# A change to a kernel

A Trainium2 kernel in Tile. Each change is traced through the code before it is run; then its result is given, and at the end why.

## The inputs

From the reference program:

~~~python
D_MODEL = 1024
BATCH = 1
SEQ = 256
DEPTH = 2
CHUNK = 64
N_META = 16
CONV_WIDTH = 31
POOL_WINDOWS = (2, 4, 8, 16)
N_POOL_GROUPS = len(POOL_WINDOWS)
POOL_GROUP = D_MODEL // N_POOL_GROUPS
D_FF = 2816
N_EXPERTS = 8
TOP_K = 2
D_FF_EXPERT = 3584
N_MIX_A = (DEPTH + 1) // 2
N_MIX_B = DEPTH // 2
N_DENSE = (DEPTH + 1) // 2
N_MOE = DEPTH // 2
RMS_EPS = 1e-6
LN_EPS = 1e-5
kernel_name = "hybrid_conv_pool_moe_encoder"
_drawn_inputs = setup_inputs
def setup_inputs(seed: int = 0) -> dict:
    key = jax.random.key(seed)
    ks = iter(jax.random.split(key, 32))
    D = D_MODEL
    def nrm(shape, fan_in):
        return jax.random.normal(next(ks), shape, jnp.float32) * (fan_in ** -0.5)
    def gain(shape):
        return 1.0 + 0.05 * jax.random.normal(next(ks), shape, jnp.float32)
    def bias(shape):
        return 0.02 * jax.random.normal(next(ks), shape, jnp.float32)
    return {
        "x": jax.random.normal(next(ks), (BATCH, SEQ, D), jnp.float32),
        "meta_tokens": jax.random.normal(next(ks), (N_META, D), jnp.float32),
        "conv_w_pw1": nrm((N_MIX_A, D, 2 * D), D),
        "conv_b_pw1": bias((N_MIX_A, 2 * D)),
        "conv_w_dw": nrm((N_MIX_A, CONV_WIDTH, D), CONV_WIDTH),
        "conv_b_dw": bias((N_MIX_A, D)),
        "conv_ln_g": gain((N_MIX_A, D)),
        "conv_ln_b": bias((N_MIX_A, D)),
        "conv_w_pw2": nrm((N_MIX_A, D, D), D),
        "conv_b_pw2": bias((N_MIX_A, D)),
        "pool_w_group": nrm((N_MIX_B, N_POOL_GROUPS, POOL_GROUP, POOL_GROUP), POOL_GROUP),
        "pool_scale": gain((N_MIX_B, D)),
        "ffn_w_gate": nrm((N_DENSE, D, D_FF), D),
        "ffn_w_up": nrm((N_DENSE, D, D_FF), D),
        "ffn_w_down": nrm((N_DENSE, D_FF, D), D_FF),
        "moe_w_router": nrm((N_MOE, D, N_EXPERTS), D),
        "moe_w_gate": nrm((N_MOE, N_EXPERTS, D, D_FF_EXPERT), D),
        "moe_w_up": nrm((N_MOE, N_EXPERTS, D, D_FF_EXPERT), D),
        "moe_w_down": nrm((N_MOE, N_EXPERTS, D_FF_EXPERT, D), D_FF_EXPERT),
        "mix_norm_g": gain((DEPTH, D)),
        "ffn_norm_g": gain((DEPTH, D)),
        "final_norm_g": gain((D,)),
    }
def setup_inputs(seed=0):
    import zlib
    import numpy as np
    out = dict(_drawn_inputs(seed))
    spreads = {}
    factors = {'conv_ln_b': 3.159}
    for name, (base, spread) in spreads.items():
        noise = np.random.default_rng([zlib.crc32(name.encode()), seed]).standard_normal(out[name].shape)
        drawn = base * np.exp(spread * noise) if base else spread * noise
        out[name] = __import__('jax').numpy.asarray(drawn.astype(out[name].dtype))
    for name, factor in factors.items():
        out[name] = (out[name] * factor).astype(out[name].dtype)
    return out
~~~

## The kernel

This version passes the check below. Parts that the changes do not touch are left out, as marked.

~~~python
import numpy as np
import concourse.bass as bass
import concourse.tile as tile
from concourse import mybir
F32 = mybir.dt.float32
F32R = mybir.dt.float32r
BF16 = mybir.dt.bfloat16
I32 = mybir.dt.int32
U32 = mybir.dt.uint32
AF = mybir.ActivationFunctionType
OP = mybir.AluOpType
PSUM = bass.MemoryType.PSUM
D = 1024
SEQ = 256
META = 16
T = SEQ + META
KC = D // 128
# ... lines 18 to 21 left out
NE = 8
# ... lines 23 to 26 left out
LN_EPS = 1e-5
RAW, RAW_BUFS, MORE_RAW = 2048, 10, (3, 2)
UNIT, W_BUFS = 1024, 4
FIRST_AHEAD, NORM_AFTER, INTERLEAVED = 3, 3, 4
WARM = [18, 18, 16, 14, 20, 48, 106]
PE_TAPS = ((4, 14), (5, TAPS), (6, TAPS), (7, TAPS))
# ... lines 33 to 39 stand in the diff
POOL_AFTER = (2, 4, 6, 7)
COLS = {}
_o = 0
for _n, _w in (("b_pw1", 16), ("w_dw", KC * TAPS), ("b_dw", KC), ("ln_g", KC), ("ln_b", KC),
               ("b_pw2", KC), ("mix_g0", KC), ("mix_g1", KC), ("ffn_g0", KC), ("ffn_g1", KC),
               ("pool_scale", KC), ("w_router", KC * NE)):
    COLS[_n] = slice(_o, _o + _w)
    _o += _w
NSMALL = _o
class Weights:
    def __init__(self, nc, raw_pool, hi_pool, lo_pool, tiles):
        self.nc, self.raw_pool, self.hi_pool, self.lo_pool = nc, raw_pool, hi_pool, lo_pool
        self.tiles, self.units = tiles, []
        for i, (_, sizes, *plain) in enumerate(tiles):
            s = 0
            for j, n in enumerate(sizes):
                self.units.append((i, s, n, j in (plain[0] if plain else ())))
# ... lines 57 to 63 stand in the diff
            self.held = pool
            return
        src, sizes, *_ = self.tiles[self.loaded]
        src = src() if callable(src) else src
        pool = pool or self.raw_pool
        t = pool.tile([128, RAW], F32, name="raw")
        s = 0
        if self.loaded == len(self.tiles) - 1:
            parts = [(n, None) for n in sizes]
        for n, behind in parts or [(sum(sizes), None)]:
            self.nc.sync.dma_start(t[:, s:s + n], src[:, s:s + n])
            if behind:
                behind()
            s += n
        self.raw[self.loaded], self.home[self.loaded] = t, pool
        self.loaded += 1
    def hi(self, upto=None):
        end = len(self.units) if upto is None else min(upto, len(self.units))
        while self.n_hi < end:
            i, s, n, plain = self.units[self.n_hi]
            if not plain and self.room >= self.ahead:
                break
            self.room += not plain
            if plain:
                self.done[self.n_hi] = (self.raw[i][:, s:s + n],)
            else:
                hi = self.hi_pool.tile([128, UNIT], F32R, name="w_hi")
                lo = self.lo_pool.tile([128, UNIT], F32R, name="w_lo")
                self.nc.scalar.copy(hi[:, :n], self.raw[i][:, s:s + n])
                self.done[self.n_hi] = (hi[:, :n], lo[:, :n])
            self.n_hi += 1
    def first(self, n_units, width):
        for j in range(n_units):
# ... lines 97 to 100 left out
            for c in range(0, n, width):
                yield self.raw[i][:, s + c:s + c + width], hi[:, c:c + width], lo[:, c:c + width]
        self.n_hi = self.n_lo = self.room = n_units
        del self.raw[0]
        self.load(self.home[0])
    def lo(self):
        while self.n_lo < self.n_hi:
            i, s, n, plain = self.units[self.n_lo]
            if not plain:
                hi, lo = self.done[self.n_lo]
                self.nc.vector.tensor_sub(lo, self.raw[i][:, s:s + n], hi.bitcast(F32))
            self.n_lo += 1
            if not plain:
                self.read(i)
    def read(self, i):
# ... lines 116 to 122 stand in the diff
            self.load(p)
    def scratch(self):
        return self.held.tile([128, RAW], F32, name="raw")
    def next(self):
        self.used += 1
        assert self.used <= self.n_lo
        return self.done.pop(self.used - 1)
    def release(self, n=1):
        for _ in range(n):
            i, *_, plain = self.units[self.freed]
            self.freed += 1
            if plain:
                self.read(i)
            else:
                self.room -= 1
        self.hi()
def body(tc, xT, w_pw1, w_pw2, w_gu, w_dn, w_pool, m_gate, m_up, m_down, small, moe_g,
# ... lines 140 to 143 left out
    PE, ACT, DVE, POOL = nc.tensor, nc.scalar, nc.vector, nc.gpsimd
    ctx = ExitStack()
    def pool(stack, name, bufs=1, **kw):
        return stack.enter_context(tc.tile_pool(name=name, bufs=bufs, reuse_waits="tile", **kw))
    ctx.enter_context(tc.manual_schedule())
    consts = pool(ctx, "consts")
    raw_pool = pool(ctx, "raw", RAW_BUFS)
    hi_pool = pool(ctx, "whi", W_BUFS)
    lo_pool = pool(ctx, "wlo", W_BUFS)
# ... lines 153 to 166 left out
    tiles = []
# ... lines 168 to 183 left out
    expert_at = {}
# ... lines 185 to 197 left out
    W = Weights(nc, raw_pool, hi_pool, lo_pool, tiles)
    load_x(0)
    W.load(parts=[(256, lambda k=k: load_x(k)) for k in (2, 4, 6)] +
           [(256, None), (512, None), (512, None)])
    W.load(parts=[(1024, None)] * 2)
# ... lines 203 to 205 left out
    POOL.iota(diff, pattern=[[1, SEQ]], base=0, channel_multiplier=-1,
              allow_small_or_imprecise_dtypes=True)
    diff_m = dconsts.tile([META, META], F32)
    POOL.iota(diff_m, pattern=[[1, META]], base=META, channel_multiplier=-1,
              allow_small_or_imprecise_dtypes=True)
    slots = consts.tile([128, 128], F32)
    POOL.iota(slots, pattern=[[1, 128]], base=1, channel_multiplier=0,
              allow_small_or_imprecise_dtypes=True)
# ... lines 214 to 226 left out
    ident = iw[0][:, :128]
# ... lines 228 to 233 left out
    twice = consts.tile([128, SMALL_CAP], F32)
# ... lines 235 to 237 left out
    g1 = consts.tile([128, KC], F32)
    def table(func):
        ACT.activation(spare, eps[:, 0:1], func)
    def rsqrt(dst, ms, e, scratch, n, p=128, beside=None):
        ev = RMS_EPS if e == 0 else LN_EPS
        s = scratch.tile([p, n], F32, name="rs_s", bufs=1)
        ACT.activation(s, ms, AF.Sqrt, bias=eps[:p, e:e + 1])
        if beside:
            beside()
        r0 = scratch.tile([p, n], F32, name="rs_r", bufs=1)
        DVE.reciprocal(r0, s)
        t1 = scratch.tile([p, n], F32, name="rs_t", bufs=1)
        DVE.scalar_tensor_tensor(t1, r0, -0.5, r0, op0=OP.mult, op1=OP.mult)
        DVE.scalar_tensor_tensor(t1, ms, ev, t1, op0=OP.add, op1=OP.mult)
        DVE.scalar_tensor_tensor(dst, t1, 1.5, r0, op0=OP.add, op1=OP.mult)
# ... lines 253 to 256 left out
        PE.matmul(ps, lhsT=w[0], rhs=x[0], start=first, stop=False)
        PE.matmul(ps, lhsT=w[0], rhs=x[1], start=False, stop=False)
        PE.matmul(ps, lhsT=w[1], rhs=x[0], start=False, stop=last)
# ... lines 260 to 274 left out
        ps = psum.tile([128, T], F32, name="mm")
# ... lines 276 to 283 left out
    def square(src, **kw):
        sq = tmp.tile([128, T], F32, name="sq", bufs=3)
# ... lines 286 to 293 left out
        PE.matmul(ps, lhsT=mean, rhs=x, start=(n == 0), stop=(n == KC - 1))
    with ExitStack() as cs:
# ... lines 296 to 305 left out
        for (raw, hi, lo), k in zip(W.first(2, 256), range(0, 2 * KC, 2)):
# ... lines 307 to 363 left out
        waiting, n_glu = [], [0]
        def evacuate(ps):
            waiting.append(ps)
# ... lines 367 to 387 left out
        W.ahead = FIRST_AHEAD
# ... lines 389 to 414 left out
        while diags:
# ... lines 416 to 436 left out
            if ABOUT in done and not cm:
                cm.append(pstat.tile([128, T], F32, name="cm"))
# ... lines 439 to 480 left out
        ws = [blocks(W.next(), KC) for _ in range(4)]
# ... lines 482 to 518 left out
    with ExitStack() as cs:
# ... lines 520 to 549 left out
        def pool_products(g, between=None):
            wh, wl = blocks(W.next(), 2)
            ps = [ppool.tile([128, 256], F32, name="pt") for _ in range(2)]
            ps.append(ppool.tile([META, 256], F32, name="pm", bufs=1))
# ... lines 554 to 563 left out
        for s in range(2):
# ... lines 565 to 571 left out
            for m in range(KC):
# ... lines 573 to 585 left out
                if s == 1:
                    g = col("mix_g1", m)
                    if last:
                        sq = square(h[:, m])
# ... lines 590 to 605 left out
        scratch = psum.tile([128, T], F32, name="mm")[:, :128]
# ... lines 607 to 610 left out
        yh, yl = (t.rearrange("p k t -> p (k t)")[:, :2 * D].rearrange("p (b d) -> p b d", b=2)
                  for t in (xh, xl))
        def weigh(g, src):
            d = slice(g * 256, g * 256 + 256)
            for b in range(2):
                r, hi, lo = rst[:, b:b + 1], yh[:, b, d], yl[:, b, d]
                ACT.activation(hi, src[b], AF.Copy, scale=r)
                DVE.scalar_tensor_tensor(lo, src[b], r, hi.bitcast(F32), op0=OP.mult,
                                         op1=OP.subtract)
# ... lines 620 to 629 left out
    xth = res.tile([128, 2, D], F32R, name="xth", bufs=1)
    xtl = res.tile([128, 2, D], F32R, name="xtl", bufs=1)
    rc = res.tile([128, 2, NE], F32, name="rc")
    posm = res.tile([128, 2, NE], F32, name="posm")
    posq = res.tile([128, 2, NE], F32, name="posq")
    rcq = res.tile([128, 2, NE, 3], F32, name="rcq")
    facts = res.tile([128, NE, 3], F32, name="facts")
    at = res.tile([128, NE], I32, name="at")
# ... lines 638 to 641 left out
    ids_i = res.tile([128, NE - 1], I32, name="ids_i")
    cnt_i = res.tile([128, 1], I32, name="cnt_i")
    rt = pool(ctx, "rt")
    with ExitStack() as cs:
# ... lines 646 to 689 left out
        def token_squares(i):
            src = feature_part(i)[0]
            to = src if i < 2 else feature_part(1)[0]
# ... lines 693 to 733 left out
        for t in range(2):
            ps = pp[:, t * NE:t * NE + NE]
            PE.matmul(ps, lhsT=upto, rhs=sel[:, t], start=True, stop=(t == 0))
            if t:
                PE.matmul(ps, lhsT=ones, rhs=sel[:, 0], start=False, stop=True)
        DVE.tensor_mul(posm, pp[:, :2 * NE].rearrange("p (t e) -> p t e", t=2), sel)
        token_squares(1)
        pc = tr[0][:, 0, 512 - NE:]
        for t in range(2):
            PE.matmul(pc, lhsT=ones, rhs=sel[:, t], start=(t == 0), stop=(t == 1))
# ... lines 744 to 749 left out
    def factors_of_tokens(beside):
# ... lines 751 to 753 left out
        DVE.tensor_scalar(mst, mst, 1.0 / D, None, op0=OP.mult)
        rsqrt(rst, mst, 0, rt, 2, beside=beside)
# ... lines 756 to 758 left out
        DVE.tensor_mul(dl, dl, rst)
        ACT.activation(ex, dl, AF.Exp)
    n_rest = NE - 1
    X = mybir.AxisListType.X
    def squares_of(scratch, i, n):
        t = scratch[:, 64 + 64 * i:64 + 64 * i + n * n_rest ** 2]
# ... lines 765 to 771 stand in the diff
        DVE.tensor_tensor(cmp, key[:, None, 1:].to_broadcast(shape),
                          key[:, 1:, None].to_broadcast(shape), op=OP.is_ge)
        DVE.reduce_sum(place, cmp, axis=X)
        DVE.memset(place_of[:, 0:1], 0.0)
        DVE.tensor_copy(place_of[:, 1:], place)
        DVE.tensor_tensor(hot, place[:, None, :].to_broadcast(shape),
                          slots[:, :n_rest, None].to_broadcast(shape), op=OP.is_equal)
# ... lines 779 to 784 stand in the diff
                          op0=OP.add)
        DVE.reduce_max(most, counts, axis=X)
        DVE.tensor_copy(cnt_i, most)
    def by_place(dst, src, scratch):
        shape = [128, 2, n_rest, n_rest]
        hot, t = squares_of(scratch, 0, 1), squares_of(scratch, 1, 2)
        DVE.tensor_tensor(t, src[:, :, None, 1:].to_broadcast(shape), hot.to_broadcast(shape),
                          op=OP.mult)
        DVE.reduce_sum(dst[:, :, 1:], t, axis=X)
        DVE.tensor_copy(dst[:, :, 0:1], src[:, :, 0:1])
    def of_tokens():
        for t in range(2):
            DVE.tensor_copy(rcq[:, t, :, 0], rst[:, t:t + 1].to_broadcast([128, NE]))
            DVE.tensor_copy(rcq[:, t, :, 1], token[:, t:t + 1].to_broadcast([128, NE]))
    wt = rt.tile([128, 2, 2], F32, name="wt")
    def weights_of_tokens(scratch):
        den = rt.tile([128, 2], F32, name="den")
        DVE.tensor_scalar(den, ex, 1.0, None, op0=OP.add)
        DVE.reciprocal(wt[:, :, 0], den)
        DVE.tensor_mul(wt[:, :, 1], wt[:, :, 0], ex)
        for t in range(2):
            DVE.tensor_scalar(rc[:, t], oh[:, t, 0], wt[:, t, 0:1], None, op0=OP.mult)
            DVE.scalar_tensor_tensor(rc[:, t], oh[:, t, 1], wt[:, t, 1:2], rc[:, t],
                                     op0=OP.mult, op1=OP.add)
        by_place(rcq[:, :, :, 2], rc, scratch)
    def rows_of_tokens(scratch):
        small, room = (scratch[:, i * NE:(i + 1) * NE] for i in range(2))
        has, row = (scratch[:, 32 + 16 * i:48 + 16 * i].rearrange("p (t e) -> p t e", t=2)
                    for i in range(2))
        t4, t4b = (scratch[:, 64 + 32 * i:96 + 32 * i].rearrange("p (t k e) -> p t k e", t=2, k=2)
                   for i in range(2))
        r4, m4 = (scratch[:, 128 + 4 * i:132 + 4 * i].rearrange("p (t k) -> p t k", t=2)
                  for i in range(2))
        s2, s4 = [128, 2, NE], [128, 2, 2, NE]
        DVE.tensor_scalar(small, place_of, float(BIG), None, op0=OP.is_ge)
        DVE.tensor_scalar(room, small, float(SMALL_CAP - CAP), float(CAP), op0=OP.mult, op1=OP.add)
        DVE.tensor_tensor(has, posm, room[:, None].to_broadcast(s2), op=OP.is_le)
        DVE.tensor_tensor(room, room, place_of, op=OP.mult)
        DVE.scalar_tensor_tensor(room, small, float(BIG * (CAP - SMALL_CAP) - CAP), room,
                                 op0=OP.mult, op1=OP.add)
        DVE.scalar_tensor_tensor(row, posm, -1.0, room[:, None].to_broadcast(s2),
                                 op0=OP.add, op1=OP.add)
        DVE.tensor_scalar(small, place_of, float(BIG - 1), None, op0=OP.not_equal)
        DVE.tensor_tensor(has, has, small[:, None].to_broadcast(s2), op=OP.mult)
        DVE.tensor_tensor(t4, oh, has[:, :, None].to_broadcast(s4), op=OP.mult)
        DVE.reduce_sum(m4, t4, axis=X)
        DVE.tensor_tensor(t4b, t4, row[:, :, None].to_broadcast(s4), op=OP.mult)
        DVE.reduce_sum(r4, t4b, axis=X)
        DVE.tensor_copy(rows_at, r4)
        DVE.tensor_mul(share, wt, m4)
    dense.close()
# ... lines 836 to 843 stand in the diff
            if width < 128:
                to = to.rearrange("p (a s) -> p a s", s=width)
                slot = slot[:, None].to_broadcast([128, 128 // width, width])
            if base:
                DVE.tensor_scalar(to, slot, float(base), own, op0=OP.add, op1=OP.is_equal)
            else:
                DVE.tensor_scalar(to, slot, own, None, op0=OP.is_equal)
    def gathered(ps, P, kk, width):
        for i in range(2):
            n = 0
            for x in (xth, xtl):
                for t in range(2):
                    PE.matmul(ps[:, i * width:(i + 1) * width],
# ... lines 857 to 862 stand in the diff
            PE.transpose(ps[:, i * n:(i + 1) * n], rows[:n, (kk + i) * 128:(kk + i + 1) * 128],
                         ident[:n, :n])
        src = ps[:, :2 * n].rearrange("p (i n) -> p i n", i=2)
        ACT.copy(x[:, :, :n], src)
        if not plain:
            DVE.tensor_sub(x[:, :, n:], src, x[:, :, :n].bitcast(F32))
    class Expert:
        def __init__(self, q, ws, pm):
            self.q, self.ws, self.pm, self.small = q, ws, pm, q >= BIG
            self.of, self.width = ("s", SMALL_CAP) if self.small else ("b", CAP)
            self.r, self.c = facts[:, q, 0:1], facts[:, q, 2:3]
            self.x = {}
        def tile(self, shape, dtype, name, bufs=1):
            return self.ws.tile(shape, dtype, name=name + self.of, bufs=bufs)
        def chunk(self, kk):
            n = self.width
            plain = kk == PLAIN_AT and not self.small
            self.x[kk] = self.tile(*(([128, 2, n], F32) if plain else ([128, 2, 2 * n], F32R)),
                                   "x%d" % kk)
            return self.x[kk], plain
        def assign(self, pos):
            self.P = self.ws.tile([128, 2, 128], F32R, name="P", bufs=2)
            assign(self.P, self.q, 0, self.width, pos)
        def features(self, kk, bank):
            x, plain = self.chunk(kk)
            n = self.width
            gathered(bank, self.P, kk, n)
            for i in range(2):
                g, src = g1[:, kk + i:kk + i + 1], bank[:, i * n:(i + 1) * n]
                ACT.activation(x[:, i, :n], src, AF.Copy, scale=g)
            if not plain:
                for i in range(2):
# ... lines 895 to 913 stand in the diff
        def factored_sums(self):
            self.sums = self.tile([128, SMALL_CAP], F32, "sums")
            DVE.tensor_scalar(self.sums, twice, self.r, None, op0=OP.mult)
        def back(self):
            ps = self.pm.tile([128, 512], F32, name="m")
            for t in range(2):
                PE.transpose(ps[:, t * 128:(t + 1) * 128], self.P[:, t].bitcast(F32), ident)
            last_PT.append(self.tile([128, 256], F32R, "PT"))
            ACT.copy(last_PT[0], ps[:, :256])
    last_PT, own_rows, fetched_rows = [], [], []
    dram = pool(ctx, "rows", space=bass.MemoryType.DRAM)
    x_rows = dram.tile([SEQ, D], F32, name="x_rows")
    y_rows = dram.tile([(BIG - 1) * CAP + (NE - BIG) * SMALL_CAP, D], F32, name="y_rows")
    def keep_rows(py, q, small):
        to, n = own_rows[q % 2], SMALL_CAP if small else CAP
        start = (BIG - 1) * CAP + (q - BIG) * n if small else q * n
        def keep(s):
            dst = to[:n, s * 512:(s + 1) * 512]
# ... lines 932 to 934 left out
        return [lambda: keep(0), lambda: keep(1), lambda: None,
                lambda: nc.scalar.dma_start(y_rows[start:start + n], to[:n])]
    def scatter(py, c, PT, pm, ws):
        y = {}
        def weigh(s, names=("yh", "yl")):
            yh, yl = y[s] = [ws.tile([128, 512], F32R, name=n, bufs=1) for n in names]
            ACT.activation(yh, py[s], AF.Copy, scale=c)
            DVE.scalar_tensor_tensor(yl, py[s], c, yh.bitcast(F32), op0=OP.mult,
                                     op1=OP.subtract)
        def rows(ps, s, ts=(0, 1)):
# ... lines 945 to 949 left out
    with ExitStack() as cs:
        ws = pool(cs, "mw", 2)
        pm = pool(cs, "mpm", 2, space=PSUM)
# ... lines 953 to 955 left out
        side = []
# ... lines 957 to 965 left out
        def project(ps, x, small, mid=None, behind=()):
# ... lines 967 to 999 left out
        def flip_small(gu, e):
            n = SMALL_CAP
            ps = pm.tile([128, 512], F32, name="m")
            for a, t in enumerate(gu):
                for j in range(4):
                    c = (a * 4 + j) * n
                    PE.matmul(ps[:, c:c + n], lhsT=t[:, j * 128:(j + 1) * 128], rhs=e.sums,
                              start=True, stop=True)
            v = ws.tile([128, 4 * n], F32, name="v", tag="ut", bufs=1)
            ACT.activation(v, ps[:, :4 * n], AF.Silu)
            DVE.tensor_mul(v, ps[:, 4 * n:], v)
            t = ws.tile([128, 4, 2 * n], F32R, name="hs", tag="hh", bufs=1)
            split(t[:, :, :n], t[:, :, n:], v.rearrange("p (j c) -> p j c", j=4))
            return t
        def down(py, hT, small, f, mid=None):
            for i in range(8):
                s, j = divmod(i, 4)
                if j % 2 == 0:
                    wh, wl = blocks(W.next(), 2)
                a, *b = [hT[:, j]] if small else flipped(hT, j)
                ps = py[s]
                first, last = f == 0 and j == 0, f == FT - 1 and j == 3
                PE.matmul(ps, lhsT=a, rhs=wh[:, j % 2], start=first, stop=False)
                if b:
                    PE.matmul(ps, lhsT=b[0], rhs=wh[:, j % 2], start=False, stop=False)
                PE.matmul(ps, lhsT=a, rhs=wl[:, j % 2], start=False, stop=last)
                if j % 2:
# ... lines 1027 to 1043 stand in the diff
            def products(ps, xs, src, first, last):
                t = w[:, n_w[0] % 2]
                n_w[0] += 1
                nc.sync.dma_start(t, src)
                for i, a in enumerate(xs):
                    PE.matmul(ps, lhsT=a, rhs=t, start=first and i == 0,
                              stop=last and i == len(xs) - 1)
# ... lines 1051 to 1072 stand in the diff
                        DVE.scalar_tensor_tensor(ht, pu, cr[:, 0:1], ht, op0=OP.mult, op1=OP.mult)
                        flip(ht, hT)
                        for s in range(2):
                            for j in range(4):
                                products(py[s], [t.bitcast(F32) for t in flipped(hT, j)],
                                         tile_of(m_down, q, f, s)[:, j * 512:(j + 1) * 512],
                                         f == 0 and j == 0, f == FT - 1 and j == 3)
                    ps = pm.tile([128, 512], F32, name="m")
                    for t in range(2):
                        PE.transpose(ps[:, t * 128:(t + 1) * 128], P[:, t].bitcast(F32), ident)
# ... lines 1083 to 1094 stand in the diff
        def all_features():
            token_lo(2)
            banks = [p.tile([128, 512], F32, name=n) for p, n in (
                (pm, "m"), (pm, "m"), (pg_pool, "pg"), (pu_pool, "pu"))]
            for kk, bank in zip((0, 6, 2, 4), banks):
                experts[0].features(kk, bank)
# ... lines 1101 to 1133 stand in the diff
            if last:
                W.ahead = LAST_AHEAD
# ... lines 1136 to 1150 stand in the diff
                        tile = res.tile([128, 2, D], F32, name="rows", tag=tag, bufs=1)
# ... lines 1152 to 1161 stand in the diff
                    kept[t, k] = (fetched_rows, own_rows)[k][t]
                    POOL.indirect_dma_start(
                        out=kept[t, k], out_offset=None, in_=y_rows[:, :],
                        in_offset=bass.IndirectOffsetOnAxis(ap=rows_at[:, t, k:k + 1], axis=0))
                def add_kept(t, k):
                    DVE.scalar_tensor_tensor(yacc[:, t], kept[t, k], share[:, t, k:k + 1],
                                             yacc[:, t], op0=OP.mult, op1=OP.add)
                assert not side
                for t in range(2):
                    for k in range(2):
# ... lines 1172 to 1181 stand in the diff
                new = experts[after_of[n_step]]
                behind = [lambda kk=kk, new=new: new.fetched(kk) for kk in range(0, KC, 2)]
            pg = pg_pool.tile([128, 512], F32, name="pg")
            hT = []
            def turn():
                if prev:
                    t, p = prev[0], prev[1]
                    hT.append(flip_small(t, p) if p.small else flip(t, flip_tiles()))
            project(pg, e.x, e.small, turn)
            W.release()
            if e.small:
                ht = [ws.tile([128, 512], F32, name=n, bufs=1) for n in ("ht", "ut")]
                ACT.copy(ht[0], pg)
                if f == 0:
                    e.factored_sums()
            else:
                ht = ws.tile([128, 512], F32, name="ht", bufs=1)
                ACT.activation(ht, pg, AF.Silu, scale=e.r)
            W.lo()
            pu = pu_pool.tile([128, 512], F32, name="pu")
            behind = project(pu, e.x, e.small, None, behind)
            W.release()
            if e.small:
                ACT.copy(ht[1], pu)
            else:
                DVE.scalar_tensor_tensor(ht, pu, e.r, ht, op0=OP.mult, op1=OP.mult)
            W.lo()
            for piece in behind:
                piece()
            if prev:
                _, p, pf = prev
                if pf == 0:
                    py_of[p.of] = sums(p.of)
                py = py_of[p.of]
                if last:
                    last_T = [[t[:, i] for i in range(2)] for t in [
                        ws.tile([128, 2, 256], F32R, name="last_T", tag="x%db" % k, bufs=1)
                        for k in (0, 2)]]
                down(py, hT[0], p.small, pf, (lambda: flip(ht, last_T)) if last else None)
                if pf == FT - 1:
                    side[:0] = keep_rows(py, p.q, p.small)
            prev = ht, e, f
        assert not side
        weigh, rows = scatter(py, experts[BIG - 1].c, last_PT[0], pm, ws)
        sq = ws.tile([128, 2, 2], F32, name="sq", bufs=1)
        r = ws.tile([128, 2], F32, name="r", bufs=1)
        junk = ws.tile([128, 512], F32, name="junk", tag="ht", bufs=1)
        cols = [slice(s * 512, s * 512 + 512) for s in range(2)]
        sums_of = {}
        def put(s):
            sums_of[s] = [p.tile([128, 512], F32, name=n)
                          for p, n in (((pg_pool, "pg"), (pu_pool, "pu")),
                                       ((py_pool, "pys0"), (py_pool, "pys1")))[s]]
            rows(sums_of[s], s)
        def add(s, t):
            y = yacc[:, t, cols[s]]
            DVE.tensor_add(y, sums_of[s][t], y)
# ... lines 1239 to 1247 stand in the diff
                    table(AF.Sqrt)
                wh, wl = blocks(W.next(), 2)
                x = [flipped(last_T, j + i) for i in range(2)]
                for i in range(2):
                    for p in range(2):
                        PE.matmul(py[s], lhsT=x[i][p], rhs=wh[:, i], start=False, stop=False)
                if s and j:
                    put(0)
                for i in range(2):
                    PE.matmul(py[s], lhsT=x[i][0], rhs=wl[:, i], start=False,
                              stop=j == 2 and i == 1)
                beside()
            if s:
                add(0, 0)
                add(0, 1)
# ... lines 1263 to 1285 stand in the diff
    chunks = lambda a: c(a.reshape(-1, 128).T)
    x = np.concatenate([i["meta_tokens"], i["x"][0]], axis=0)
    a = {}
    a["xT"] = c(x.reshape(T, KC, 128).transpose(2, 1, 0))
    w = i["conv_w_pw1"][0].reshape(KC, 128, 2, KC, 128)
# ... lines 1291 to 1293 left out
    w = np.stack([i["ffn_w_gate"][0], i["ffn_w_up"][0]], axis=1).reshape(KC, 128, 2, FC, 128)
# ... lines 1295 to 1312 left out
    a["small"] = c(np.concatenate([parts[n] for n in COLS], axis=1))
    a["moe_g"] = c(i["ffn_norm_g"][1])
# ... lines 1315 to 1328 left out
~~~

## The check

Each version is built for the chip and then run in the instruction-level simulator with its race detector on. The run must end, and the outputs must be finite and agree with the reference within bounds. A version can fail by a data race, a semaphore race, a deadlock, NaN or inf, wrong values, a read of memory that it has not written, or a refusal by the build. The simulator fills memory that was never written with NaN and refuses most reads of bytes that still belong to an earlier tile. Tile gives a tile its slot at its first write; tiles of one tag take their slots in the order in which the code first writes them, while other ready work may be reordered; a deadlock over slots is found when the kernel is built. The race detector takes semaphore waits and drains, with what follows from them, as order. Queue order serves between TensorE's matmuls and transposes, except in the row-tile case below; on another engine it does not order a compute instruction's write after an earlier compute instruction's read, whatever the distance. It also counts as data races, when nothing orders them, two engines on one PSUM bank and 32-partition quadrant, reads included; two matmuls from different row tiles of one tiling mode into one bank and quadrant; and two Pool instructions in which different Q7 cores both read or both write the same 16 partitions, the cores being counted from each operand's start partition. A wait on an engine's compute instruction covers its earlier compute instructions. Most reads of SBUF or PSUM bytes last written under another tensor's name are refused, padding included.

## Change 1, to the kernel above

~~~diff
--- before.py
+++ after.py
@@ -33,7 +33,7 @@
 DG, SOONER, SUMS_LAG = 8, 12, 2
 ABOUT = 5
 LINE = 16
-ALONE, SUMS_FROM, QUIET = 6, 3, 3
+ALONE, IDS_AT, COUNT_AT, SUMS_FROM, QUIET = 6, 1, 2, 4, 3
 PLAIN_AT = 6
 BIG, CAP, SMALL_CAP = 5, 128, 64
 LAST_AHEAD, LAST_FLIP, LAST_TABLE = 3, 3, (0, 2)
@@ -57,7 +57,7 @@
                 s += n
         self.left = [len(sizes) for _, sizes, *_ in tiles]
         self.raw, self.home, self.done, self.ahead = {}, {}, {}, W_BUFS
-        self.held, self.room = None, 0
+        self.held, self.once, self.room = None, None, 0
         self.loaded = self.n_hi = self.n_lo = self.used = self.freed = 0
     def load(self, pool=None, parts=None):
         if self.loaded == len(self.tiles):
@@ -116,7 +116,8 @@
         self.left[i] -= 1
         if not self.left[i]:
             del self.raw[i]
-            self.load(self.home[i])
+            if self.home[i] is not self.once:
+                self.load(self.home[i])
     def more(self, pool, stack, i):
         p = pool(stack, "more_raw%d" % i, MORE_RAW[i])
         for _ in range(MORE_RAW[i]):
@@ -765,7 +766,7 @@
         return t.rearrange("p (t q e) -> p t q e", t=n, q=n_rest)
     def places(scratch):
         hot, cmp = (squares_of(scratch, i, 1)[:, 0] for i in range(2))
-        key, place, most = scratch[:, :NE], scratch[:, NE:NE + n_rest], scratch[:, 2 * NE:2 * NE + 1]
+        key, place = scratch[:, :NE], scratch[:, NE:NE + n_rest]
         shape = [128, n_rest, n_rest]
         DVE.scalar_tensor_tensor(key, counts, float(NE), slots[:, :NE], op0=OP.mult,
                                  op1=OP.subtract)
@@ -779,6 +780,10 @@
         DVE.tensor_tensor(cmp, hot, slots[:, None, :n_rest].to_broadcast(shape), op=OP.mult)
         DVE.reduce_sum(place, cmp, axis=X)
         DVE.tensor_copy(ids_i, place)
+    def count_most(scratch):
+        hot, cmp = (squares_of(scratch, i, 1)[:, 0] for i in range(2))
+        most = scratch[:, 0:1]
+        shape = [128, n_rest, n_rest]
         DVE.tensor_tensor(cmp, hot, counts[:, None, 1:].to_broadcast(shape), op=OP.mult)
         DVE.reduce_sum(counts[:, 1:], cmp, axis=X)
         DVE.tensor_scalar(counts[:, BIG:], counts[:, BIG:], float(CAP - SMALL_CAP), None,
@@ -836,8 +841,8 @@
     hs.close()
     cds.close()
     W.more(pool, ctx, 1)
-    yacc = pool(ctx, "yacc").tile([128, 2, D], F32, name="yacc")
-    POOL.memset(yacc, 0.0)
+    W.once = pool(ctx, "once")
+    W.load(W.once)
     def assign(P, q, base, width, pos):
         for t in range(2):
             to, slot, own = P[:, t], slots[:, :width], pos[:, t, q:q + 1]
@@ -857,6 +862,10 @@
                               lhsT=x[:, t, (kk + i) * 128:(kk + i + 1) * 128],
                               rhs=P[:, t, :width], start=(n == 0), stop=(n == 3))
                     n += 1
+    def fetch_rows(rows, q, n):
+        POOL.indirect_dma_start(
+            out=rows[:n], out_offset=None, in_=x_rows[:, :],
+            in_offset=bass.IndirectOffsetOnAxis(ap=at[:n, q:q + 1], axis=0))
     def gathered_rows(x, rows, kk, n, pm, plain):
         ps = pm.tile([128, 512], F32, name="m")
         for i in range(2):
@@ -895,19 +904,17 @@
                     g, src = g1[:, kk + i:kk + i + 1], bank[:, i * n:(i + 1) * n]
                     DVE.scalar_tensor_tensor(x[:, i, n:], src, g, x[:, i, :n].bitcast(F32),
                                              op0=OP.mult, op1=OP.subtract)
-        def factors(self):
-            ps = self.pm.tile([128, 512], F32, name="m")
+        def factors(self, n=3):
+            self.f = self.pm.tile([128, 512], F32, name="m")
             for t in range(2):
-                PE.matmul(ps[:, :3], lhsT=self.P[:, t].bitcast(F32), rhs=rcq[:, t, self.q],
-                          start=(t == 0), stop=(t == 1))
-            DVE.tensor_copy(facts[:, self.q], ps[:, :3])
-            DVE.tensor_copy(at[:, self.q:self.q + 1], ps[:, 1:2])
+                PE.matmul(self.f[:, :n], lhsT=self.P[:, t].bitcast(F32),
+                          rhs=rcq[:, t, self.q, :n], start=(t == 0), stop=(t == 1))
+        def known(self, n=3):
+            DVE.tensor_copy(facts[:, self.q, :n], self.f[:, :n])
+            DVE.tensor_copy(at[:, self.q:self.q + 1], self.f[:, 1:2])
         def fetch(self, rows):
-            n = self.width
             self.rows = rows
-            POOL.indirect_dma_start(
-                out=rows[:n], out_offset=None, in_=x_rows[:, :],
-                in_offset=bass.IndirectOffsetOnAxis(ap=at[:n, self.q:self.q + 1], axis=0))
+            fetch_rows(rows, self.q, self.width)
         def fetched(self, kk):
             x, plain = self.chunk(kk)
             gathered_rows(x, self.rows, kk, self.width, self.pm, plain)
@@ -1027,17 +1034,15 @@
                     if i == LAST_FLIP and mid:
                         mid()
                     beside()
-        def second_groups():
-            count = nc.values_load(cnt_i[0:1, 0:1], min_val=0, max_val=SEQ + CAP - SMALL_CAP,
-                                   skip_runtime_bounds_check_because="a count of the SEQ tokens")
+        def second_groups(count):
             hT = flip_tiles()
-            x = {kk: ws.tile([128, 2, 128], F32, name="x", tag="x%ds" % kk, bufs=1)
-                 for kk in range(0, KC, 2)}
-            w = ws.tile([128, 2, 512], F32, name="w", tag="yh", bufs=1)
-            ht = ws.tile([128, 512], F32, name="ut", bufs=1)
+            tile = raw_pool.tile([128, RAW], F32, name="raw")
+            x = tile[:, :1024].rearrange("p (k s) -> p k s", k=KC)
+            w = tile[:, 1024:].rearrange("p (n c) -> p n c", n=2)
+            ht = ws.tile([128, 512], F32, name="ht", bufs=1)
             cr = ws.tile([128, LINE], F32, name="cr2", bufs=1)[:, :3]
-            PT = hT[0][0][:, :256]
             P = ws.tile([128, 2, 128], F32R, name="P", bufs=2)
+            PT = ws.tile([128, 256], F32R, name="PT", tag="PTb", bufs=1)
             pg, pu = [p.tile([128, 512], F32, name=n) for p, n in ((pg_pool, "pg"), (pu_pool, "pu"))]
             py = sums("s")
             n_w = [0]
@@ -1051,22 +1056,20 @@
             with tc.If(count > CAP, preferred_fallthrough_block=False):
                 for q in range(NE):
                     assign(P, q, CAP if q < BIG else SMALL_CAP, 128, posq)
-                    for kk in range(0, KC, 2):
-                        ps = pm.tile([128, 512], F32, name="m")
-                        gathered(ps, P, kk, 128)
-                        for i in range(2):
-                            ACT.activation(x[kk][:, i], ps[:, i * 128:(i + 1) * 128], AF.Copy,
-                                           scale=g1[:, kk + i:kk + i + 1])
                     ps = pm.tile([128, 512], F32, name="m")
                     for t in range(2):
                         PE.matmul(ps[:, :3], lhsT=P[:, t].bitcast(F32), rhs=rcq[:, t, q],
                                   start=(t == 0), stop=(t == 1))
                     DVE.tensor_copy(cr, ps[:, :3])
+                    DVE.tensor_copy(at[:, q:q + 1], ps[:, 1:2])
+                    fetch_rows(fetched_rows[0], q, 128)
+                    for kk in range(0, KC, 2):
+                        gathered_rows(x[:, kk:kk + 2], fetched_rows[0], kk, 128, pm, True)
                     for f in range(FT):
                         for src, ps in ((m_gate, pg), (m_up, pu)):
                             for k in range(KC):
                                 p, i = divmod(k, KC // 2)
-                                products(ps, [x[k - k % 2][:, k % 2]],
+                                products(ps, [x[:, k]],
                                          tile_of(src, q, f, p)[:, i * 512:(i + 1) * 512],
                                          k == 0, k == KC - 1)
                         ACT.activation(ht, pg, AF.Silu, scale=cr[:, 0:1])
@@ -1083,12 +1086,13 @@
                     ACT.copy(PT, ps[:, :256])
                     weigh, rows = scatter(py, cr[:, 2:3], PT, pm, ws)
                     for s in range(2):
-                        weigh(s, ("ht", "yl"))
+                        weigh(s)
                         for t in range(2):
                             ps = pm.tile([128, 512], F32, name="m")
                             rows([ps], s, [t])
                             y = yacc[:, t, s * 512:(s + 1) * 512]
                             DVE.tensor_add(y, ps, y)
+                norm_and_store()
         experts = {0: Expert(0, ws, pm)}
         experts[0].assign(posm)
         after_assign()
@@ -1101,33 +1105,33 @@
         factors_of_tokens(all_features)
         exponentials()
         scratch = ws.tile([128, 256], F32, name="scratch", tag="PTb", bufs=1)
-        places(scratch)
-        by_place(posq, posm, scratch)
-        for q in range(1, NE):
-            expert_at[q] = nc.values_load(
-                ids_i[0:1, q - 1:q], engines=(mybir.EngineType.SP,), min_val=1, max_val=NE - 1,
-                skip_runtime_bounds_check_because="each is one of experts 1 to 7")
         of_tokens()
-        weights_of_tokens(scratch)
-        second_groups()
         gain1 = [ws.tile([128, 256], F32, name="gain1", tag="x%ds" % kk, bufs=1)
                  for kk in range(0, KC, 2)]
         for i, t in enumerate(gain1):
-            nc.scalar.dma_start(t, bass.AP(tensor=moe_g.tensor, offset=moe_g.offset + i * 256,
+            nc.gpsimd.dma_start(t, bass.AP(tensor=moe_g.tensor, offset=moe_g.offset + i * 256,
                                            ap=[[0, 128], [1, 256]]))
         table(AF.Silu)
-        side += [experts[0].factors, lambda: rows_of_tokens(scratch),
-                 lambda: DVE.tensor_add(twice, ident[:, :64], ident[:, 64:128])]
+        side += [lambda: experts[0].factors(2),
+                 lambda: (experts[0].known(2), places(scratch)),
+                 lambda: (count_most(scratch), by_place(posq, posm, scratch)),
+                 lambda: (weights_of_tokens(scratch),
+                          DVE.tensor_add(twice, ident[:, :64], ident[:, 64:128]))]
+        before = lambda: None
         for q in range(1, NE):
             e = experts[q] = Expert(q, ws, pm)
-            side += [lambda e=e: e.assign(posq), e.factors]
+            side += [lambda e=e, before=before: (before(), e.assign(posq)), e.factors]
+            before = e.known
             if q == BIG - 1:
-                side.append(e.back)
+                before = lambda e=e: (e.known(), e.back())
+        side.append(before)
         after_of = {ALONE - 1: BIG}
         for n_step, (q, f) in enumerate(steps):
             if f == FT - 1 and q + 1 not in (BIG, NE):
                 after_of[n_step] = q + 1
         prev, py_of, n_fetched = None, {}, 0
+        def fetch(q):
+            experts[q].fetch(fetched_rows[n_fetched % 2])
         for n_step, (q, f) in enumerate(steps):
             e = experts[q]
             last = n_step == len(steps) - 1
@@ -1136,15 +1140,24 @@
                 gain = W.scratch()
                 nc.scalar.dma_start(gain[:, :D], bass.AP(
                     tensor=final_g.tensor, offset=final_g.offset, ap=[[0, 128], [1, D]]))
+            if n_step == IDS_AT:
+                for i in range(1, NE):
+                    expert_at[i] = nc.values_load(
+                        ids_i[0:1, i - 1:i], engines=(mybir.EngineType.SP,), min_val=1,
+                        max_val=NE - 1,
+                        skip_runtime_bounds_check_because="each is one of experts 1 to 7")
+            if n_step == COUNT_AT:
+                count = nc.values_load(cnt_i[0:1, 0:1], min_val=0,
+                                       max_val=SEQ + CAP - SMALL_CAP,
+                                       skip_runtime_bounds_check_because="a count of SEQ tokens")
             if n_step == SUMS_FROM:
+                yacc = W.once.tile([128, 2, D], F32, name="raw")
                 x_of = {}
-                def sums_begin(t):
+                def gains(t):
                     x_of[t] = ws.tile([128, D], F32, name="x_of", tag="yh", bufs=1)
-                    DVE.tensor_add(x_of[t], xth[:, t].bitcast(F32), xtl[:, t].bitcast(F32))
-                def gains(t):
                     for i, g in enumerate(gain1):
-                        x = x_of[t][:, i * 256:(i + 1) * 256]
-                        DVE.tensor_mul(x, x, g)
+                        c = slice(i * 256, (i + 1) * 256)
+                        DVE.tensor_mul(x_of[t][:, c], yacc[:, t, c], g)
                     nc.gpsimd.dma_start(x_rows[t * 128:(t + 1) * 128], x_of[t])
                 def freed():
                     for rows, tag in ((own_rows, "xth"), (fetched_rows, "xtl")):
@@ -1152,10 +1165,11 @@
                         rows += [tile[:, i] for i in range(2)]
                 pieces = []
                 for t in range(2):
-                    pieces += [lambda t=t: sums_begin(t),
-                               lambda t=t: DVE.tensor_add(yacc[:, t], x_of[t], yacc[:, t]),
+                    pieces += [lambda t=t: DVE.tensor_add(yacc[:, t], xth[:, t].bitcast(F32),
+                                                          xtl[:, t].bitcast(F32)),
                                lambda t=t: gains(t)]
-                side[:0] = pieces + [freed]
+                temp = ws.tile([128, 256], F32, name="scratch", tag="ut", bufs=1)
+                side[:0] = pieces + [freed, lambda: rows_of_tokens(temp)]
             if n_step == len(steps) - 1:
                 kept = {}
                 def bring(t, k):
@@ -1172,10 +1186,11 @@
                         bring(t, k)
                 side += [lambda: None] * 5
                 side += [lambda t=t, k=k: add_kept(t, k) for t in range(2) for k in range(2)]
-            if n_step + 1 in after_of:
-                new = after_of[n_step + 1]
-                assert n_step > SUMS_FROM
-                experts[new].fetch(fetched_rows[n_fetched % 2])
+            if n_step + 1 in after_of and n_step > SUMS_FROM:
+                fetch(after_of[n_step + 1])
+                n_fetched += 1
+            if n_step in after_of and n_step - 1 <= SUMS_FROM:
+                fetch(after_of[n_step])
                 n_fetched += 1
             behind = []
             if n_step in after_of:
@@ -1239,9 +1254,10 @@
         def squares(s, t):
             ACT.activation(junk, yacc[:, t, cols[s]], AF.Square, scale=D ** -0.5,
                            accum_out=sq[:, s, t:t + 1])
-        o = [ws.tile([128, 512], F32, name="o", tag=k, bufs=1) for k in ("x4b", "ut")]
+        o = [[ws.tile([128, 512], F32, name="o", tag=k, bufs=1), own_rows[t][:, :512]]
+             for t, k in enumerate(("x4b", "ut"))]
         def gained(t):
-            POOL.tensor_mul(o[t], yacc[:, t, cols[0]], gain[:, :512])
+            POOL.tensor_mul(o[t][0], yacc[:, t, cols[0]], gain[:, :512])
         for s in range(2):
             for j in range(0, 4, 2):
                 if (s, j) == LAST_TABLE:
@@ -1263,23 +1279,26 @@
             weigh(s, (("yh", "yl"), ("hh", "hl"))[s])
         warm(pm.tile([128, 512], F32, name="m")[:, :128], WARM[4])
         put(1)
-        for t in range(2):
-            gained(t)
-            squares(0, t)
-        for t in range(2):
-            add(1, t)
-            squares(1, t)
-        DVE.tensor_add(sq[:, 0], sq[:, 0], sq[:, 1])
-        rsqrt(r, sq[:, 0], 0, ws, 2)
-        for t in range(2):
-            for s in range(2):
-                y, f = yacc[:, t, cols[s]], r[:, t:t + 1]
-                if s == 0:
-                    y = o[t]
-                    ACT.activation(y, y, AF.Copy, scale=f)
-                else:
-                    DVE.scalar_tensor_tensor(y, y, f, gain[:, 512:D], op0=OP.mult, op1=OP.mult)
-                (nc.scalar, nc.sync)[s].dma_start(out[t * 128:(t + 1) * 128, cols[s]], y)
+        def norm_and_store(add=lambda s, t: None):
+            for t in range(2):
+                gained(t)
+                squares(0, t)
+            for t in range(2):
+                add(1, t)
+                squares(1, t)
+            DVE.tensor_add(sq[:, 0], sq[:, 0], sq[:, 1])
+            rsqrt(r, sq[:, 0], 0, ws, 2)
+            for t in range(2):
+                for s in range(2):
+                    y, f = o[t][s], r[:, t:t + 1]
+                    if s == 0:
+                        ACT.activation(y, y, AF.Copy, scale=f)
+                    else:
+                        DVE.scalar_tensor_tensor(y, yacc[:, t, cols[1]], f, gain[:, 512:D],
+                                                 op0=OP.mult, op1=OP.mult)
+                    (nc.scalar, nc.sync)[s].dma_start(out[t * 128:(t + 1) * 128, cols[s]], y)
+        norm_and_store(add)
+        second_groups(count)
     ctx.close()
 def layout(i):
     c = np.ascontiguousarray
~~~

### Trace

1. The hunks in order.
- Constants: `IDS_AT`=1 and `COUNT_AT`=2 are new; `SUMS_FROM` goes from 3 to 4.
- `Weights.once`; `read` skips the reload when the home pool is `once`.
- `count_most` is split from `places`; `most` moves to `scratch[:, 0:1]`.
- Pool "yacc" and its memset go; pool "once" (bufs 1, tag "raw") takes one weight load.
- `fetch_rows` is factored out. `factors` is split into `factors` (PSUM tag "m", `self.f`) and `known`.
- `second_groups` takes `count`; `x` and `w` come from a `raw_pool` tile; tags "ht", "PTb", "yh"; rows are fetched into `fetched_rows[0]`; the `If` ends with `norm_and_store()`.
- `places`, `by_place`, `weights_of_tokens` move into `side`; the `gain1` DMAs move to GpSimd.
- The `values_load` calls move into steps 1 and 2. `yacc` is a tile of `W.once`. `temp` takes tag "ut". The fetch rule changes.
- `o` gains `own_rows[t][:, :512]`; `second_groups(count)` comes last.

2. Is `most` or `hot` clobbered? `squares_of` starts at column 64+64i with n·49 columns: `hot` 64..113, `cmp` 128..177, `t` 128..226, within 256. `most` at column 0 overwrites `key[:, 0]` after the last read of `key`. `hot` is written in `places` and survives until `count_most`, `by_place` and `weights_of_tokens`, which write none of its columns.

3. Can the one-slot pool "once" carry both tiles? The weight tile is [128, 2048] fp32, 8 KiB; `yacc` is [128, 2, 1024] fp32, 8 KiB, the same name "raw". The loaded tile stands behind at most 10+2 (+3) tiles in flight, roughly tile 13 to 16 of the expert stream. `tile_of(m_gate, q, f, p)` with p=0,1 and `tile_of(m_down, q, f, s)` give six tiles of 2048 per step, five or four in step 0, which has no `down`. Steps 0 to 3 consume about 22 tiles, so the weight tile is finished before the first write to `yacc` in step 4. `if self.home[i] is not self.once` stops a competing reload.

4. Who first writes `yacc`? `DVE.tensor_add(yacc[:, t], xth[:, t]..., xtl[:, t]...)` covers each half whole, so the memset is not missed. `gains(t)` follows and fills `x_of[t]` in four 256-column slices. `x_of[0]` and `x_of[1]` share tag "yh", bufs 1; the first is released by its DMA to `x_rows`.

5. Order of `side`: four opening items, then two per expert 1..7, then `before`: 19 items. `experts[0].known(2)` must be traced before `ACT.activation(ht, pg, AF.Silu, scale=e.r)` in step 0. The old list already needed `factors` as item 0 inside `project`; now two items are needed. The `beside()` calls of `project` are in lines left out. `expert_at` must exist before an expert-1 weight tile is loaded; with FT = 3584/512 = 7 and six tiles a step, expert 0 holds about 40 tiles, and a look-ahead of about 13 from step 1 stays inside them.

6. `factors(2)` reads `rcq[:, t, 0, :2]`, written by `of_tokens()`. `facts[:, 0, 2]` is never written. Its reader `self.c` is used only as `experts[BIG - 1].c`, expert 4, whose `known()` copies three columns after `weights_of_tokens` (item 3) has filled `rcq[..., 2]`. No unwritten read there.

7. Does `self.f` starve tag "m" (2 slots)? `f` lives from one side item to the next. Between two `beside()` calls a `flip` may take one other slot and releases it through its own copies, which do not depend on `known`. For expert 4, `known(), back()` reads `f` before `back` needs a slot. Two further live tiles before `known` are not visible in printed lines.

8. Tag "PTb", bufs 1: `scratch`, then `back`'s tile ("PT"+"b"), then the new `PT`. The last read of `scratch` is item 3; `back` runs at item 12. `last_PT[0]` is last read in `put(1)`, ahead of `second_groups`. The chain is linear.

9. Tag "ut", bufs 1: `temp` is created at step 4 and first written by `rows_of_tokens(temp)`, six items after the insertion. All its accesses lie within that one call. Steps below `ALONE`=6 appear to be the big expert 0 (`after_of = {ALONE - 1: BIG}`), so `ht[1]` and `v` do not yet exist. `share` needs `wt`, written at item 3.

10. The fetch rule: `after_of` has key 5. At step 4, `n_step > SUMS_FROM` is false. At step 5, `n_step - 1 <= 4` holds, so expert 5 is fetched into `fetched_rows[0]`. This needs `freed` (item 6 of the insertion) within step 4; `down` alone calls `beside()` inside its eight-trip loop, four times if under `if j % 2`, and `project` adds its own. Key 6 (f = FT−1 of expert 0, if it is step 6) is fetched at step 5 by the first rule, ahead of key 5: it takes slot 0 and expert 5 takes slot 1. This corrects the slot named above; the slots are still distinct and each expert keeps `self.rows`.

11. The tail: `own_rows[t][:, :512]` is written by VectorE after the `keep_rows` DMA and after `add_kept(t, 1)` read it; all are accesses of one tile, tracked by Tile. `yacc` is no longer scaled in place, so the `If` body can add to it and store again. `add` defaults to a no-op there.

12. Tag "ht", bufs 1, in `second_groups`. `junk` has tag "ht" and is written in `squares` during `norm_and_store(add)`. The new `ht = ws.tile(..., name="ht", bufs=1)` is first written inside the `If` by `ACT.activation(ht, pg, AF.Silu, ...)`. At the end of that same `If`, `norm_and_store()` calls `squares`, which writes the old `junk` again. So `junk` is live until the end of the `If` body, while `ht` needs the single slot of that tag at the start. `junk` is released only after `squares`; `squares` reads `yacc` after `DVE.tensor_add(y, ps, y)`, which depends through `py`, `hT` and `flip(ht, hT)` on the write of `ht`. Does a line separate the tags? `junk = ws.tile([128, 512], F32, name="junk", tag="ht", bufs=1)` is unchanged and one object. The cycle is traced whether or not the branch is taken at run time.

13. The remaining places. `o[t][0]` has tags "x4b" and "ut", and the `If` claims neither for a new tile. `rsqrt` makes fresh "rs_*" tiles in sequence. The `raw_pool` tile needs a free slot; `gain` holds one slot of `held`, and others are released as loads end. `gathered_rows` with `plain` writes an fp32 view, legal for ScalarE. `py = sums("s")` follows `add(1, t)`.

14. Weighing: step 12 shows two tiles of a one-slot tag that must be live together, on every schedule: `ht` waits for `junk`'s release, which waits on work derived from `ht`. A deadlock over slots is found at build, before any race or value could appear. The side-list timings of steps 5 and 10 are only possible faults. The forecast is a deadlock.

Verdict before the run: it deadlocks (chance of passing: 22 in 100).

### Result

The version deadlocked.

~~~text
DeadlockException: Deadlock detected!
Tile ht_12289 (needed by I-12356, InstActivation from kernel.py::1075) is waiting for a slot of tag 'ht' (without tag= or offset=, a tile's tag is its name) of pool 'mw' (bufs=1); all of that tag's slots are held by junk_12186.
If the tiles on a line above must be live at the same time, raise bufs= for their tag or give some of them another tag.
  line 1344, in kernel: with tile.TileContext(nc) as tc:
~~~

## Trying a fix

Step 12 found it: ht_12289 is the `ht` of `second_groups`, first written by I-12356, the Silu activation at kernel.py::1075, and junk_12186 holds the only slot of tag 'ht' in pool 'mw' until `squares` in the branch's closing `norm_and_store()`. The two need different tags.

~~~diff
--- before.py
+++ after.py
@@ -1040,5 +1040,5 @@
             x = tile[:, :1024].rearrange("p (k s) -> p k s", k=KC)
             w = tile[:, 1024:].rearrange("p (n c) -> p n c", n=2)
-            ht = ws.tile([128, 512], F32, name="ht", bufs=1)
+            ht = ws.tile([128, 512], F32, name="ht", tag="x0b", bufs=1)
             cr = ws.tile([128, LINE], F32, name="cr2", bufs=1)[:, :3]
             P = ws.tile([128, 2, 128], F32R, name="P", bufs=2)
~~~

Tag "x0b" already holds 512 four-byte elements per partition, so no space is added. Its last tile, `last_T[0]`, once `flip(ht, last_T)` has filled it, is read only by the closing `down` products, before the branch, and nothing in `norm_and_store()` claims that tag. `junk` keeps "ht" alone. The remaining risk is a fault hidden behind the deadlock: the second store to `out`, the `raw_pool` tile, the timing of the side list, or values. Those leave the odds moderately good. Chance of passing: 66 in 100.

The patched version passed the check.

The run confirms that the slot cycle is gone and that nothing it hid fails the check; the patched version was not run on a chip. The printed lines do not show whether the checked run took the branch `tc.If(count > CAP, ...)`, so the pass shows that the slots can be ordered, not that the values computed in the branch are right. The tags of `flip_tiles` stand in left-out lines, so that none of them takes "x0b" in a harmful way rests on the build that passed. The patch cures the fault and gives up nothing of the change. "The two need different tags" goes too far as a rule about slots: `bufs=2` for "ht" would also separate them, where SBUF has the room for a second slot. "read only by the closing `down` products" means the tail's own loop over `flipped(last_T, j + i)`.

## Why change 1 failed

The deciding rule comes from the message: tiles that must be live at the same time cannot share a one-slot tag. A tile keeps its slot until its last use, and the `squares` in the branch is such a use of `junk`.

The `junk` line also stands in the first kernel. There `second_groups()` ran before the step loop with its `ht` named "ut", and `junk` was used only in the tail.

On a chip. The build stops while the instructions are being ordered, so no program exists and nothing reaches a chip.

The trace in hindsight. Step 12 decided it, with the tag and the two tiles.

Step 5's count holds: 4+14+1 = 19. Step 10 is false on "`freed` (item 6 of the insertion)": `pieces` holds two items for each of two `t`, so `freed` is the fifth of six inserted items. `rows_of_tokens(temp)` is the sixth, as step 9 has it.

Steps 3, 5, 7, 9, 10 and 13 rested on left-out lines (`tiles`, `steps`, `beside()` calls); step 3's tile counts and step 10's key 6 were guesses. The patched version keeps those lines and passes, which settles for the simulator only that they do no harm, not that the counts are right.

To carry over. When a block is moved or a helper gains a second call, check every tile that the helper captures from outside: its life now runs to its use in the last call that uses it. Until then it holds one slot of its tag, and the other tiles of that tag must fit in the slots that remain. With `bufs=1` none remains, so no other tile of the tag may be first written in between if the captured tile's later use depends on that write.
